# A change to a kernel

A Trainium2 kernel in raw Bass. Each change is traced through the code before it is run; then its result is given, and at the end why.

## The inputs

From the reference program:

~~~python
D_MODEL = 1024
BATCH = 1
SEQ = 256
DEPTH = 1
D_MIX = D_MODEL
HEAD_DIM = 64
RET_WIDTH = D_MIX // 2
SB_WIDTH = D_MIX - RET_WIDTH
N_RET_HEADS = RET_WIDTH // HEAD_DIM
N_SB_HEADS = SB_WIDTH // HEAD_DIM
RET_CHUNK = 128
SB_BLOCK = 128
ROPE_BASE = 10000.0
IN_COLS = 4 * RET_WIDTH + 3 * SB_WIDTH
N_KEYS = 128
N_EXPERTS = N_KEYS * N_KEYS
PEER_HEADS = 8
PEER_TOPK = 16
PEER_QDIM = 256
PEER_HALF = PEER_QDIM // 2
PEER_BLOCK = 128
EPS = 1e-6
N_ATTN_HEADS = 8
N_KV_GROUPS = 2
HEADS_PER_GROUP = N_ATTN_HEADS // N_KV_GROUPS
ATTN_WIDTH = N_ATTN_HEADS * HEAD_DIM
CONV_WIDTH = D_MODEL - ATTN_WIDTH
KV_WIDTH = N_KV_GROUPS * HEAD_DIM
N_BRANCH = 3
CMP_BLOCK = 32
CMP_STRIDE = 16
CMP_HIDDEN = 4 * HEAD_DIM
SEL_BLOCK = 64
SEL_TOPK = 16
WINDOW = 512
Q_BLOCK = 128
CONV_K = 3
D_FF = 4 * D_MODEL
IN_WIDTH = ATTN_WIDTH + 6 * KV_WIDTH + N_BRANCH * N_ATTN_HEADS + 3 * CONV_WIDTH
NEG = -1e30
FORCE_BONUS = 1e4
_drawn_inputs = setup_inputs
def setup_inputs(seed=0):
    out = dict(first_inputs(seed))
    for name, value in second_inputs(seed + 1).items():
        if name != "x":
            out[name + "_2"] = value
    return out
def setup_inputs(seed=0):
    import zlib
    import numpy as np
    out = dict(_drawn_inputs(seed))
    spreads = {}
    factors = {'g_mix_norm_2': 3.368,
     'g_q_2': 8.0,
     'g_k_2': 8.0,
     'b_cmp1_2': 8.0,
     'b_cmp2_2': 38.911,
     'g_out_2': 4.856,
     'g_ffn_norm_2': 4.425}
    for name, (base, spread) in spreads.items():
        noise = np.random.default_rng([zlib.crc32(name.encode()), seed]).standard_normal(out[name].shape)
        drawn = base * np.exp(spread * noise) if base else spread * noise
        out[name] = __import__('jax').numpy.asarray(drawn.astype(out[name].dtype))
    for name, factor in factors.items():
        out[name] = (out[name] * factor).astype(out[name].dtype)
    return out
~~~

## The kernel

This version passes the check below. Parts that the changes do not touch are left out, as marked.

~~~python
from contextlib import ExitStack
import numpy as np
import concourse.bass as bass
from concourse import mybir
ALU = mybir.AluOpType
ACT = mybir.ActivationFunctionType
AX = mybir.AxisListType
F32 = mybir.dt.float32
F32R = mybir.dt.float32r
U32 = mybir.dt.uint32
I32 = mybir.dt.int32
P = 128
NB = 2
T = NB * P
D = 1024
KC = D // P
# ... lines 17 to 19 left out
CHUNK = 512
# ... lines 21 to 23 left out
RING = 2
# ... lines 25 to 41 left out
R = NH // NG
ZW = 2840
DFF = 4096
# ... lines 45 to 51 left out
C3 = float(np.float32(TWO_PI - C1 - np.float64(np.float32(TWO_PI - C1))))
FAR = -1e32
CONST = {}
def constants():
# ... lines 56 to 64 stand in the diff
    for b in range(NB):
        t = b * P + i
        far = t[:, None] - np.arange(T)[None, :]
        dist[:, b] = np.where(far >= 0, -far, FAR)
# ... lines 69 to 76 left out
    at, out = 0, []
    for name, a in parts.items():
        a = np.asarray(a, np.float32).reshape(P, -1)
        CONST[name] = (at, at + a.shape[1])
# ... lines 81 to 83 left out
def decay_table():
# ... lines 85 to 87 left out
    table = np.empty((P, 2, NH, P))
    for h in range(NH):
        table[:, 0, h] = np.where(rel >= 0, np.exp(log_g[h] * np.maximum(rel, 0)), 0)
        table[:, 1, h] = np.exp(log_g[h] * (P + rel))
# ... lines 92 to 101 stand in the diff
    + [("wq", j, "act") for j in range(4)] + [("dn", j, "act") for j in range(LEAD)]
    + [x for j in range(STEPS) for x in ([("dn", j + LEAD, "act")] if j + LEAD < STEPS else []) + [("ex", j, None)]]
    + [("win2", j, "act") for j in range(6)] + [("cmp", j, None) for j in range(2)]
# ... lines 105 to 108 left out
NTH = {(k, j): n for n, (k, j, _) in enumerate(STREAM)}
# ... lines 110 to 124 left out
class Chain:
    def __init__(self, eng, sem):
        self.eng, self.sem, self.n = eng, sem, 0
    def __call__(self, ins):
        self.n += 1
        ins.then_inc(self.sem, 1)
        self.eng.wait_ge(self.sem, self.n)
    def restart(self):
        self.eng.sem_clear(self.sem)
        self.n = 0
def two_blocks(nc, a, out, stop=None):
    ctx = ExitStack()
    with ctx:
        def sb(name, shape, dt=F32):
            return ctx.enter_context(nc.sbuf_tensor(name, shape, dt))
        def sem(name):
            return ctx.enter_context(nc.semaphore(name))
        n_const = a["const"].shape[1]
        const = sb("const", [P, n_const])
        x_tok = sb("x_tok", [P, NB, D])
        h_tok = sb("h_tok", [P, NB, D])
        hT_hi = sb("hT_hi", [P, KC, T], F32R)
        hT_lo = sb("hT_lo", [P, KC, T], F32R)
        pages = sb("pages", [P, 4 * D])
# ... lines 149 to 155 stand in the diff
        w_hi = sb("w_hi", [P, PARTS, PART], F32R)
# ... lines 157 to 162 stand in the diff
        cbias = sb("cbias", [P, 2, 2])
        w2 = sb("w2", [P, 2, 2, HD])
        b2 = sb("b2", [1, 2, HD])
        topi = sb("topi", [P, NB, 2, PK], U32)
# ... lines 167 to 181 left out
        arena = sb("arena", [P, 16384])
        ps = ctx.enter_context(nc.psum_tensor("ps", [P, 8, 512], F32))
        psf = ps[:, :, :].rearrange("p b n -> p (b n)")
        def con(name, *dims):
            lo, hi = CONST[name]
            v = const[:, lo:hi]
            return v
        ident, ones = con("ident"), con("ones")
        PAGES = [pages[:, k * D:(k + 1) * D] for k in range(4)]
        GATE1, GATE2 = late[:, 512:512 + D], PAGES[3]
        proj = arena[:, 0:NB * 3584].rearrange("p (b n) -> p b n", b=NB)
        qT = arena[:, 7168:8192].rearrange("p (c t) -> p c t", c=4)
        kT = arena[:, 8192:9216].rearrange("p (c t) -> p c t", c=4)
        tiles = arena[:, 9216:15360].rearrange("p (k n) -> p k n", k=4)
        ada_places = [pages[:, :], arena[:, 0:4096], arena[:, 4096:8192], arena[:, 8192:12288]]
        trig = arena[:, 15360:15488].rearrange("p (f b n) -> p f b n", f=2, b=NB)
# ... lines 198 to 203 stand in the diff
        def heads(v):
            return v.rearrange("p b (h d) -> p b h d", d=HD)
# ... lines 206 to 256 left out
        ld_ident, ld_const, ld_x, ld_pos, ld_c, ld_gain, ld_early, ld_keys, ld_gates, ld_late, ld_cmp = (
            sem(s) for s in ("ld_ident", "ld_const", "ld_x", "ld_pos", "ld_c", "ld_gain", "ld_early", "ld_keys", "ld_gates",
                             "ld_late", "ld_cmp"))
        ada_in = [sem(f"ada_in{k}") for k in range(ADA_FIRST)]
        w_in_slot = [sem(f"w_in_slot{k}") for k in range(RING)]
        w_used = sem("w_used")
        split_hi = sem("split_hi")
        split_lo = sem("split_lo")
        split_lo_pool = sem("split_lo_pool")
# ... lines 266 to 272 stand in the diff
        late_free ksum zrms zstd kv_ready kv_copied blk_ready hdn hdn_out kcmp kvar kstd kcn_ready vcmp_out kct_copied
        s_done s_max p_ready p_masked p_sum pt_done pt_out o_done o_out cs_done c_max c_exp c_ready c_tr c_out co_done co_out
        u_ready u_shifted conv_out fvar fstd relu_done u2_ready fin x_out stored choose0 choose1""".split()
        S = {n: sem(n) for n in names}
# ... lines 277 to 279 left out
        def emptied_count(kind, j):
            return EMPTIED[NTH[kind, j]][2]
        def pair(kind, j):
# ... lines 283 to 290 stand in the diff
                eng.wait_ge(w_used, RAW_BEFORE[n + 1])
            else:
                eng.wait_ge(parts_used, SPLIT_BEFORE[n + 1])
        def slot_left(eng, n):
            if STREAM[n][0] in RAW:
                eng.wait_ge(w_used, RAW_BEFORE[n + 1])
            elif n in BY_POOL:
                eng.wait_ge(split_lo_pool, SPLIT_BEFORE[n + 1] - POOL0)
            else:
                eng.wait_ge(split_lo, rests(SPLIT_BEFORE[n + 1]))
# ... lines 301 to 304 left out
        def part_of(kind, raw, u, cols=CHUNK):
# ... lines 306 to 309 left out
        def split_part(kind, v, u, cols=CHUNK):
# ... lines 311 to 315 left out
        def column(v, first):
# ... lines 317 to 342 left out
            return not isinstance(i, int) or i + LEAD < STEPS
        @block.sync
# ... lines 345 to 357 stand in the diff
            def weights(n):
                kind, j, _ = STREAM[n]
                slot = wring[:, n % RING, :]
                if n >= RING:
                    slot_left(sp, n - RING)
                cols = slice(j * CHUNK, (j + 1) * CHUNK)
                if kind == "dn":
                    src, dst = a["peer_down"][j * P:(j + 1) * P, :], slot
                elif kind == "cmp":
                    src = a["w_cmp1"][j].rearrange("(m p) n -> p m n", p=P)
                    dst = slot.rearrange("p (m n) -> p m n", n=CF)
                elif kind == "down":
                    src = a["w_down"][cols, :].rearrange("(f p) n -> p f n", p=P)
                    dst = slot.rearrange("p (f n) -> p f n", n=D)
                else:
                    w = a[{"win": "w_in", "wout": "w_out", "wq": "w_query", "win2": "w_in2",
                           "wo": "w_o", "up": "w_up"}[kind]]
                    last = min((j + 1) * CHUNK, w.shape[1])
                    src = w[:, j * CHUNK:last].rearrange("(k p) n -> p k n", p=P)
                    dst = slot.rearrange("p (k n) -> p k n", k=KC)[:, :, 0:last - j * CHUNK]
                sp.dma_start(dst, src).then_inc(w_in_slot[n % RING], 16)
            for j in range(ADA_FIRST):
                ada_weights(j)
            sp.dma_start(gains[:, :, :], a["gains"]).then_inc(ld_gain, 16)
            for n in range(RING):
                weights(n)
            sp.dma_start(const[:, hi:], a["const"][:, hi:]).then_inc(ld_const, 16)
            sp.dma_start(posi[:, :], a["positions"].rearrange("(b p) -> p b", p=P),
                         allow_slow_non_contiguous=True).then_inc(ld_pos, 16)
            sp.dma_start(spare[:, :], a["decay"]).then_inc(ld_early, 16)
            sp.dma_start(rgain, a["ret_gain"].partition_broadcast(P)).then_inc(ld_early, 16)
            for k, name in enumerate(("sb_q", "sb_k", "sb_out", "g_q")):
                sp.dma_start(small[:, k, :], a[name].partition_broadcast(P)).then_inc(ld_early, 16)
            sp.dma_start(small[:, 4:7, :].rearrange("p k d -> p (k d)"),
                         a["g_k"].partition_broadcast(P)).then_inc(ld_early, 16)
            sp.dma_start(peT[:, :, :], a["pe"]).then_inc(ld_cmp, 16)
# ... lines 394 to 403 stand in the diff
            sp.dma_start(keys.rearrange("p c n -> p (c n)"), a["keys"]).then_inc(ld_keys, 16)
            for n in range(NTH["wq", RING], down_next):
                weights(n)
            def expert_slots(i, k):
                down, up = slot_parts(i)
                if has_down(i):
# ... lines 410 to 412 left out
                    elif k == 0:
                        slot_left(sp, down_next - RING)
                        sp.wait_ge(split_lo, rests(down - PARTS))
                    else:
                        sp.wait_ge(split_lo, rests(down - PARTS))
# ... lines 418 to 422 left out
                sp.wait_ge(split_lo, rests(up - PARTS))
# ... lines 424 to 430 left out
            sp.wait_ge(S["late_free"], 1)
            sp.dma_start(late[:, 0:3 * HW], a["conv_w"].partition_broadcast(P)).then_inc(ld_late, 16)
            for n in range(first_late + RING, len(STREAM)):
                weights(n)
            for b in range(NB):
                sp.wait_ge(S["x_out"], b + 1)
                sp.dma_start(out[b * P:(b + 1) * P, :], x_tok[:, b, :]).then_inc(S["stored"], 16)
            sp.wait_ge(S["stored"], 16 * NB)
        @block.tensor
        def _(pe):
            def slot(n, inner):
                pe.wait_ge(w_in_slot[n % RING], 16 * (n // RING + 1))
                return wring[:, n % RING, :].rearrange("p (k n) -> p k n", n=inner)
            def free_banks(n):
                place = EMPTIED[n][0]
                if STREAM[n][0] == "win":
                    if place:
                        pe.wait_ge(emptied_by["act"], place)
                    return 0
                if place >= 2:
# ... lines 451 to 464 stand in the diff
                else:
                    pe.wait_ge(split_lo, rests(SPLIT_BEFORE[n] + u + 1))
            def token_part(kind, u, bank, cols):
                hi, lo = (split_part(kind, v, u, cols) for v in (w_hi, w_lo))
# ... lines 469 to 477 left out
            def column_part(bank, u):
                hi, lo = (v[:, u, :].rearrange("p (k n) -> p k n", n=P) for v in (w_hi, w_lo))
# ... lines 480 to 485 left out
            def row_part(u, first, last):
                hi, lo = (v[:, u, :].rearrange("p (s n) -> p s n", n=512) for v in (w_hi, w_lo))
# ... lines 488 to 495 left out
            def by_tokens(kind, j, rounds=None):
                n = NTH[kind, j]
                bank = free_banks(n)
# ... lines 499 to 503 left out
            def by_columns(kind, j):
                n = NTH[kind, j]
                bank = free_banks(n)
# ... lines 507 to 509 left out
            def turn_round(src, what):
# ... lines 511 to 514 left out
                mm.then_inc(S["tr_done"], 1)
            def turn_h(count, src, scale=lambda b, k: b):
                for b in range(NB):
                    pe.wait_ge(S["h_ready"], count - 1 + b)
                    for k in range(KC):
                        at = 4 * 512 + k * T + b * P
                        mm = pe.matmul(psf[:, at:at + P], src(b, k), diag[:, scale(b, k), :], start=True, stop=True)
                        if b == 1 and k % 4 == 3:
# ... lines 523 to 534 stand in the diff
                pe.wait_ge(S["tr_copied_act"], r)
                pe.wait_ge(S["tr_copied_dve"], r)
            def head_scores(bank, b4):
                for n, (jb, ib) in enumerate(PAIRS):
                    for c in range(4):
                        lo = HD * b4
# ... lines 541 to 552 left out
            def log_stays(b4):
                ls = tiles[:, 2 * b4 + 1, :].rearrange("p (k n) -> p k n", k=3)
                pe.wait_ge(S["sb_ls"], b4 + 1)
                pe.matmul(ps[:, 4, :], con("after"), ls[:, 0, :], start=True, stop=True)
                pe.matmul(ps[:, 5, :], con("after"), ls[:, 1, :], start=True, stop=False)
                pe.matmul(ps[:, 5, :], ones, ls[:, 2, :], start=False, stop=True)
# ... lines 559 to 591 stand in the diff
            turn_round(lambda k, b: h_tok[:, b, k * P:(k + 1) * P], KC)
# ... lines 593 to 615 stand in the diff
                        mm = pe.transpose(psf[:, at:at + P], proj[:, b, k * P:(k + 1) * P], ident)
# ... lines 617 to 623 stand in the diff
                h_stands(3, half)
            def key_scores(j):
                pe.wait_ge(emptied_by["act"], emptied_count("wq", j))
                if j >= 2:
                    pe.wait_ge(S["sub_out"], j - 1)
                for b in range(NB):
                    for i in range(4):
                        mm = pe.matmul(ps[:, 4 + 2 * (j % 2) + b, i * NKEY:(i + 1) * NKEY],
                                       qryT[:, 4 * j + i, b * P:(b + 1) * P], keys[:, 4 * j + i, :], start=True, stop=True)
                mm.then_inc(S["sub_done"], 1)
            by_columns("wq", 0)
# ... lines 635 to 640 stand in the diff
            for j in range(1, LEAD - 1):
                by_columns("dn", j)
# ... lines 643 to 648 left out
            with pe.Fori(0, T // (2 * OB * OT)) as turn:
                for q in range(2 * OB):
                    pe.wait_ge(S["onehot_ready"], turn * (2 * OB) + (q + 1))
                    if q % 2 == 0:
                        pe.wait_ge(S["spread_out"], turn * OB + (q // 2 + 1))
# ... lines 654 to 662 left out
            def expert_products(i, k):
                down, up = slot_parts(i)
                if has_down(i):
                    pe.wait_ge(emptied_by["act"], i + (out_next - 2))
# ... lines 667 to 691 left out
            pe.wait_ge(emptied_by["act"], emptied_count("win2", 5))
# ... lines 693 to 702 left out
            def scores(i):
                br, lo = i // 2, HD * (i % 2)
# ... lines 705 to 710 left out
            def weigh(i):
                br, pt, bank = i // 2, ptile[:, i % 2, :], bank_set(i)
                pe.wait_ge(S["p_ready"], i + 1)
                for n, (jb, ib) in enumerate(PAIRS):
                    for r in range(R):
                        lo = r * P if ib == 0 else 512 + r * T + jb * P
# ... lines 717 to 752 left out
            for b in range(NB):
                for h in range(NH):
                    lo, g = HD * (h % 2), h // R
# ... lines 756 to 786 left out
            last = DFF // CHUNK - 1
# ... lines 788 to 796 left out
        def _(act):
            own = Chain(act, act_own)
            def squares(b0, width, view, row):
                for b in range(NB):
                    act.activation(view(b)[1], view(b)[0], ACT.Square,
                                   accum_out=st[:, row, b0 + b:b0 + b + 1]).then_inc(S["sumsq"], 1)
            def add_squares(j, wait, count, junk):
                act.wait_ge(S[wait], count)
                cols = slice(j * CHUNK, (j + 1) * CHUNK)
                for b in range(NB):
                    act.activation(junk[:, b, 0:CHUNK], x_tok[:, b, cols], ACT.Square,
                                   accum_out=st[:, 0, NB * j + b:NB * j + b + 1]).then_inc(S["sumsq"], 1)
            def root(cols, src, dst, wait, count, done):
                act.wait_ge(S[wait], count)
                rows = (cols + 15) // 16
                cols = min(cols, 16)
                act.activation(st[:, dst:dst + rows, 0:cols], st[:, src:src + rows, 0:cols], ACT.Sqrt)\
                    .then_inc(S[done], 1)
            def split(kind, j, acts=None, last=None):
                n = NTH[kind, j]
                act.wait_ge(w_in_slot[n % RING], 16 * (n // RING + 1))
                for u in range(PARTS):
                    if acts is not None:
                        if last is not None:
                            act.wait_ge(parts_used, SPLIT_BEFORE[last] + u + 1)
                        act.copy(a_hi[:, u, :], acts[:, u, :]).then_inc(S["a_hi_ready"], 1)
                    if SPLIT_BEFORE[n]:
                        act.wait_ge(parts_used, SPLIT_BEFORE[n] + u + 1 - PARTS)
                    act.copy(split_part(kind, w_hi, u, width(kind, j)),
                             part_of(kind, wring[:, n % RING, :], u, width(kind, j))).then_inc(split_hi, 1)
            def h_round(r, order=(0, 1), gain=None, full=0):
                for n, half in enumerate(order):
                    cols = slice(half * 4, half * 4 + 4)
                    if full:
                        act.wait_ge(S["h_scaled"], full - 1 + n)
                        ins = act.copy(hT_hi[:, cols, :], h_full[:, cols, :])
                    else:
                        act.wait_ge(S["h_turned"], 2 * r - 1 + n)
# ... lines 835 to 842 left out
            def copy_round(r, dst):
                act.wait_ge(S["tr_done"], r)
                act.copy(dst, psf[:, 4 * 512:6 * 512]).then_inc(S["tr_copied_act"], 1)
# ... lines 846 to 852 stand in the diff
            root(NB, 1, 2, "var", 1, "std")
            h_round(1, full=2)
            split("win", S_Q)
# ... lines 856 to 869 left out
            act.wait_ge(S["angles"], 1)
            act.activation(trig[:, :, :, :], turns, ACT.Sin).then_inc(S["trig_ready"], 1)
# ... lines 872 to 888 left out
            copy_round(2, qT.rearrange("p c t -> p (c t)"))
            split("wout", 0)
# ... lines 891 to 899 stand in the diff
            for j in range(2):
                if j == 1:
                    split("wq", 0)
# ... lines 903 to 905 left out
            def take_scores(j):
                bank = 4 + 2 * (j % 2)
                act.wait_ge(S["sub_done"], j + 1)
                act.copy(score[:, :, 2 * j:2 * j + 2, :].rearrange("p b h n -> p b (h n)"), ps[:, bank:bank + 2, :])\
                    .then_inc(S["sub_out"], 1)
            for j in range(4):
                split(*(("wq", j + 1) if j < 3 else ("dn", 0)))
# ... lines 913 to 918 stand in the diff
                b0 = 2 * ((EMPTIED[down0][0] + k) % 2)
                act.activation(acts[k % LEAD].rearrange("p f t -> p (f t)"), psf[:, b0 * 512:b0 * 512 + 1024],
                               ACT.Gelu).then_inc(emptied_by["act"], 1)
# ... lines 922 to 941 left out
            with act.Fori(0, T // (4 * TT)) as turn:
                for q in range(4):
                    group, e, u = turn * 4 + q, q % 2, q // 2
                    if e == 0:
                        act.wait_ge(gates_stored[u], turn * 16 + 16)
                    act.wait_ge(S["onehot_used"], turn * 8 + (OB + 2 * q + 2))
                    at = (4 + 2 * e) * 512
                    act.copy(spread[u][:, :, e * TT:(e + 1) * TT],
                             psf[:, at:at + TT * NKEY].rearrange("p (t n) -> p n t", n=NKEY)).then_inc(S["spread_out"], 1)
# ... lines 951 to 954 left out
            def expert_split(i, k, up, parts, last_up=None):
                par, landed = ring_turn(i, up)
                act.wait_ge(w_in_slot[par], landed)
                for u in range(PARTS):
                    if last_up is not None:
                        act.wait_ge(parts_used, last_up + (u + 1))
                        act.copy(a_hi[:, u, :], acts[k][:, u, :]).then_inc(S["a_hi_ready"], 1)
                    act.wait_ge(parts_used, parts + (u + 1 - PARTS))
                    act.copy(w_hi[:, u, :], wring[:, par, u * PART:(u + 1) * PART]).then_inc(split_hi, 1)
# ... lines 964 to 980 left out
            for b in range(NB):
                act.wait_ge(S["x2_ready"], b + 1)
                act.activation(ptile[:, b, 0:D], x_tok[:, b, :], ACT.Square, accum_out=st[:, 0, b:b + 1])\
                    .then_inc(S["sumsq"], 1)
# ... lines 985 to 1025 left out
            def exp_batch(i):
                act.wait_ge(S["s_max"], i + 1)
                for b in range(NB):
                    for r in range(R):
                        lo, n = (r * P, P) if b == 0 else (512 + r * T, T)
# ... lines 1031 to 1080 left out
        def _(pool):
# ... lines 1082 to 1094 left out
            for n in BY_POOL:
                for u in range(PARTS):
                    pool.wait_ge(split_hi, SPLIT_BEFORE[n] + u + 1)
                    hi, lo = (split_part(STREAM[n][0], v, u) for v in (w_hi, w_lo))
# ... lines 1099 to 1133 left out
        def _(dve):
            own = Chain(dve, dve_own)
            def rstd(turn, n, width):
                dve.tensor_scalar(st[:, 1, 0:n], st[:, 0, 0:n], 1.0 / width, EPS, ALU.mult, ALU.add)\
                    .then_inc(S["var"], 1)
                dve.wait_ge(S["std"], turn)
                own(dve.reciprocal(st[:, 3, 0:n], st[:, 2, 0:n]))
            def copy_round(r, dst):
                dve.wait_ge(S["tr_done"], r)
                dve.tensor_copy(dst, psf[:, 6 * 512:8 * 512]).then_inc(S["tr_copied_dve"], 1)
            def split(kind, j, acts=None, step=None, parts=range(PARTS)):
                n = NTH[kind, j]
                for u in parts:
# ... lines 1147 to 1149 left out
                    hi, lo = (split_part(kind, v, u, width(kind, j)) for v in (w_hi, w_lo))
                    dve.tensor_tensor(lo, part_of(kind, wring[:, n % RING, :], u, width(kind, j)), hi, ALU.subtract)\
                        .then_inc(split_lo, 1)
            def h_round(r, order=(0, 1), gain=None, shift=None):
                if shift is not None:
                    for half in range(2):
                        dve.wait_ge(S["h_turned"], 2 * r - 1 + half)
# ... lines 1157 to 1159 left out
                        ins.then_inc(S["h_scaled"], 1)
                for n, half in enumerate(order):
                    cols = slice(half * 4, half * 4 + 4)
# ... lines 1163 to 1173 left out
                    ins.then_inc(S["h_split"], 1)
# ... lines 1175 to 1182 left out
            def scales(turn, n, width, sums, halves=False):
                dve.wait_ge(S["sumsq"], sums)
                if halves:
                    own(dve.tensor_tensor(st[:, 0, 0:n], st[:, 0, 0:n], st[:, 0, n:2 * n], ALU.add))
                rstd(turn, n, width)
                for b in range(NB):
                    for k in range(b, n, NB):
                        ins = dve.tensor_scalar(diag[:, k, :], ident, st[:, 3, k:k + 1], None, ALU.mult)
# ... lines 1191 to 1207 stand in the diff
            dve.wait_ge(ld_const, 16)
            own(dve.tensor_copy(posf[:, :], posi[:, :]))
# ... lines 1210 to 1224 left out
            ins.then_inc(S["angles"], 1)
# ... lines 1226 to 1242 left out
            def sb_weights(b4):
                t = tiles[:, 2 * b4, :]
                dve.wait_ge(S["sb_cum"], b4 + 1)
                dve.tensor_tensor(t, t, psf[:, 4 * 512:7 * 512], ALU.add).then_inc(S["sb_logw"], 1)
# ... lines 1247 to 1254 left out
            split("win", S_K)
            sq_, sk_ = (heads(proj[:, :, (4 + k) * HW:(5 + k) * HW]) for k in range(2))
# ... lines 1257 to 1262 stand in the diff
            split("win", R_Q)
            dve.wait_ge(emptied_by["act"], emptied_count("win", S_K))
            head_sums(5, sk_, flat)
            dve.tensor_scalar(st[:, 4:6, :], st[:, 4:6, :], 1.0 / HD, EPS, ALU.mult, ALU.add).then_inc(S["var_s"], 1)
# ... lines 1267 to 1280 stand in the diff
            dve.wait_ge(S["rot_ready"], 2)
            for b4 in range(2):
# ... lines 1283 to 1289 left out
            dve.tensor_scalar(st[:, 5, :], st[:, 5, :], 1.0 / HD, EPS, ALU.mult, ALU.add).then_inc(S["var_s"], 1)
# ... lines 1291 to 1309 left out
            dve.wait_ge(S["ret_y_out"], 2)
            ysum = st[:, 4, :].rearrange("p (b h) -> p b h", b=NB)
# ... lines 1312 to 1318 stand in the diff
            own(dve.reciprocal(st[:, 8, :], st[:, 6, :]))
            own(dve.tensor_tensor(yr, yr, over_heads(8), ALU.mult))
# ... lines 1321 to 1324 left out
            h_round(2, (1, 0))
            split("wout", 1)
# ... lines 1327 to 1332 stand in the diff
                gated = tiles[:, 0, 0:1024].rearrange("p (b n) -> p b n", b=NB)
                own(dve.tensor_tensor(gated, ps[:, b0:b0 + 2, :],
                                      GATE1[:, cols].unsqueeze(1).to_broadcast([P, NB, CHUNK]), ALU.mult))
                own(dve.tensor_tensor(x_tok[:, :, cols], x_tok[:, :, cols], gated, ALU.add))
                dve.sem_inc(emptied_by["dve"], 1)
                dve.sem_inc(S["x1_ready"], 1)
            scales(2, NB, D, 6, halves=True)
# ... lines 1340 to 1345 stand in the diff
                def __call__(self, op):
                    for b in range(NB):
# ... lines 1348 to 1363 left out
            with dve.Fori(0, PH // 2) as turn:
                dve.wait_ge(S["sub_out"], turn + 1)
# ... lines 1366 to 1483 left out
            for v in range(2):
                for hi in range(2):
                    win = kvA[:, v, :, :].rearrange("p g (n m two) -> p two m g n", two=2, m=8)
# ... lines 1487 to 1509 left out
            def bias_batch(i):
# ... lines 1511 to 1514 left out
                lo, hi = CONST["dist"]
# ... lines 1516 to 1559 left out
            def compressed_scores():
                dve.wait_ge(S["cs_done"], 1)
                lo, hi = CONST["cdist"]
# ... lines 1563 to 1571 left out
            def compressed_weights():
                lo, hi = CONST["cmask"]
# ... lines 1574 to 1604 left out
            for j in range(2):
                if j == 1:
                    split("up", 0, parts=range(PARTS - 1))
                b0, cols = pair("wo", j), slice(j * CHUNK, (j + 1) * CHUNK)
                stands(dve, "wo", j)
                own(dve.tensor_tensor(x_tok[:, :, cols], x_tok[:, :, cols], ps[:, b0:b0 + 2, :], ALU.add))
                dve.sem_inc(emptied_by["dve"], 1)
# ... lines 1612 to 1615 left out
            for j in range(DFF // CHUNK + 1):
# ... lines 1617 to 1620 left out
                if j < DFF // CHUNK:
                    t = uT[:, j % 2, :, :].rearrange("p f t -> p (f t)")
                    dve.wait_ge(emptied_by["act"], emptied_count("up", j))
# ... lines 1624 to 1628 left out
def kernel(**inputs):
    from concourse import bacc
    from concourse.bass_utils import run_bass_kernel_spmd
    def of(name):
        return np.asarray(inputs[name])
    def put(a):
        return np.ascontiguousarray(a)
    arrays = {
        "x": of("x")[0],
        "c": of("c").reshape(KC, P).T,
# ... lines 1639 to 1644 stand in the diff
        "ret_gain": of("ret_norm_gain")[0],
        "sb_q": of("sb_q_gain")[0],
        "sb_k": of("sb_k_gain")[0],
# ... lines 1648 to 1676 left out
~~~

## The check

Each version is built for the chip and then run in the instruction-level simulator with its race detector on. The run must end, and the outputs must be finite and agree with the reference within bounds. A version can fail by a data race, a semaphore race, a deadlock, NaN or inf, wrong values, a read of memory that it has not written, or a refusal by the build. The simulator fills memory that was never written with NaN and refuses most reads of bytes that still belong to an earlier tile.

## Change 1, to the kernel above

~~~diff
--- before.py
+++ after.py
@@ -56,9 +56,9 @@
     i = np.arange(P)
     parts = {
         "ident": np.eye(P),
+        "ones": np.ones((P, P)),
         "after": i[:, None] > i[None, :],
         "before": i[:, None] < i[None, :],
-        "ones": np.ones((P, P)),
     }
     dist = np.empty((P, NB, T))
     cdist = np.empty((P, NB, CSTEP))
@@ -92,10 +92,13 @@
     return (table * HD ** -0.5).astype(np.float32).reshape(P, -1)
 R_Q, R_K, R_V, R_G, S_Q, S_K, S_V = range(7)
 WIN = (S_Q, S_K, R_Q, R_K, S_V, R_V, R_G)
-ADA = 12
 ADA_FIRST = 4
-M_SHIFT, M_SCALE, M_GATE = 0, KC, 2 * KC
-M_SHIFT2, M_SCALE2, M_GATE2 = 3 * KC, 4 * KC, 5 * KC
+ADA_SECOND = (6, 7, 8, 9)
+ADA_GATE1 = (4, 5)
+ADA_GATE2 = (10, 11)
+ADA = ADA_SECOND + ADA_GATE1 + ADA_GATE2
+GROUPS = CHUNK // P
+M_SHIFT, M_SCALE, M_SHIFT2, M_SCALE2 = 0, KC, 3 * KC, 4 * KC
 G_1, G_2, G_MIX, G_OUT, G_FFN = range(5)
 STREAM = (
     [("win", j, "act") for j in WIN] + [("wout", j, "dve") for j in range(2)]
@@ -149,7 +152,7 @@
         spare = sb("spare", [P, 2 * D])
         late = sb("late", [P, 1536])
         diag = sb("diag", [P, 4, P])
-        modc = sb("modc", [P, 6 * KC])
+        modc = sb("modc", [P, 5 * KC])
         gains = sb("gains", [P, 5, KC])
         small = sb("small", [P, 7, HD])
         wring = sb("wring", [P, RING, SLOT])
@@ -157,6 +160,7 @@
         w_lo = sb("w_lo", [P, PARTS, PART], F32R)
         csilu = sb("csilu", [P, 2, KC])
         adab = sb("adab", [P, 6 * KC])
+        adab_rows = sb("adab_rows", [12, CHUNK])
         posi = sb("posi", [P, NB], I32)
         posf = sb("posf", [P, NB])
         st = sb("st", [P, 10, 16])
@@ -198,6 +202,7 @@
         ang = late[:, 512:576].rearrange("p (b n) -> p b n", b=NB)
         turns = late[:, 576:704].rearrange("p (f b n) -> p f b n", f=2, b=NB)
         ang2 = late[:, 704:832].rearrange("p (f b n) -> p f b n", f=2, b=NB)
+        ada_sum = arena[:, 15488:16000]
         rot = [late[:, 512 + k * 512:1024 + k * 512].rearrange("p (h d) -> p h d", d=HD // 2) for k in range(2)]
         decay = spare[:, :].rearrange("p (k h i) -> p k h i", k=2, h=NH)
         rgain = late[:, 0:HW]
@@ -266,7 +271,7 @@
         parts_used = sem("parts_used")
         emptied_by = {"act": sem("emptied_by_act"), "dve": sem("emptied_by_dve")}
         dve_own, act_own, pool_own = sem("dve_own"), sem("act_own"), sem("pool_own")
-        names = """silu_c h_scaled ada_used mod_ready gate_rows gate_out sumsq var std h_ready h_turned h_split tr_done tr_copied_act tr_copied_dve angles trig_ready
+        names = """silu_c h_scaled ada_summed ada_used mod_ready gate_out sumsq var std h_ready h_turned h_split tr_done tr_copied_act tr_copied_dve angles trig_ready
         rot_ready ret_scores ret_decayed ret_y ret_y_out ret_gate var_s std_s sbq_ready sb_z sb_abs sb_exp sb_L sb_ls sb_cum
         sb_logw sb_w sb_y sb_y_out y_ready x1_ready qry_ready sub_done sub_out
         tr_hi a_hi_ready a_lo_ready score_max exp_done sel_ready sel_turned cur_ready onehot_raw onehot_ready onehot_used spread_out weighed x2_ready
@@ -283,8 +288,13 @@
             return 0 if kind == "win" else 2 * (EMPTIED[NTH[kind, j]][0] % 2)
         def ada_landed(eng, j):
             first = j < ADA_FIRST
-            eng.wait_ge(ada_in[j if first else 0], 16 if first else 16 * (j - ADA_FIRST + 2))
-            return ada_places[j if first else 0]
+            eng.wait_ge(ada_in[j if first else 0], 16 if first else 16 * (ADA.index(j) + 2))
+            return ada_places[j if first else 0].rearrange("p (k n) -> p k n", n=CHUNK)
+        sum_place = {j: ada_places[j][:, 0:CHUNK] for j in range(ADA_FIRST)}
+        sum_place.update({j: ada_sum for j in ADA_SECOND})
+        sum_place.update({j: spare[:, D + n * CHUNK:D + (n + 1) * CHUNK] for n, j in enumerate(ADA_GATE2)})
+        def summed(j):
+            return list(sum_place).index(j) + 1
         def stands(eng, kind, j):
             n = NTH[kind, j]
             if kind in RAW:
@@ -345,13 +355,18 @@
         def _(sp):
             sp.dma_start(csilu[:, 0, :], a["c"]).then_inc(ld_c, 16)
             sp.dma_start(adab[:, :], a["ada_b"]).then_inc(ld_c, 16)
-            lo, hi = CONST["ident"]
-            sp.dma_start(const[:, lo:hi], a["const"][:, lo:hi]).then_inc(ld_ident, 16)
+            sp.dma_start(adab_rows[:, :], a["ada_b_rows"]).then_inc(ld_c, 16)
+            hi = CONST["ones"][1]
+            sp.dma_start(const[:, 0:hi], a["const"][:, 0:hi]).then_inc(ld_ident, 16)
             sp.dma_start(x_tok[:, :, :], a["x"].rearrange("(b p) n -> p b n", p=P)).then_inc(ld_x, 16)
             def ada_weights(j):
                 first = j < ADA_FIRST
                 if not first:
-                    sp.wait_ge(S["ada_used"], 1 if j == ADA_FIRST else j)
+                    n = ADA.index(j)
+                    if n and ADA[n - 1] in sum_place:
+                        sp.wait_ge(S["ada_summed"], summed(ADA[n - 1]))
+                    else:
+                        sp.wait_ge(S["ada_used"], ADA_FIRST + n if n else 1)
                 sp.dma_start(ada_places[j if first else 0].rearrange("p (k n) -> p k n", k=KC),
                              a["ada_w"][:, j * CHUNK:(j + 1) * CHUNK].rearrange("(k p) n -> p k n", p=P))\
                     .then_inc(ada_in[j if first else 0], 16)
@@ -394,10 +409,10 @@
             sp.dma_start(cbias[:, :, :], a["b_cmp1"]).then_inc(ld_cmp, 16)
             sp.dma_start(w2[:, :, :, :], a["w_cmp2"].rearrange("v (f p) d -> p v f d", p=P)).then_inc(ld_cmp, 16)
             sp.dma_start(b2[:, :, :], a["b_cmp2"]).then_inc(ld_cmp, 16)
-            ada_weights(ADA_FIRST)
+            ada_weights(ADA[0])
             for n in range(len(WIN)):
                 weights(n + RING)
-                ada_weights(ADA_FIRST + 1 + n)
+                ada_weights(ADA[n + 1])
             for n in range(len(WIN) + RING, NTH["wq", RING]):
                 weights(n)
             sp.wait_ge(S["h_ready"], 4)
@@ -451,14 +466,26 @@
                     who, count = BY_PLACE[place - 2]
                     pe.wait_ge(emptied_by[who], count)
                 return 2 * (place % 2)
-            def ada(j):
-                w = ada_landed(pe, j).rearrange("p (k n) -> p k n", n=CHUNK)
-                for g in range(CHUNK // P):
-                    at = 3 * 512 + CHUNK // P * j + g
-                    for k in range(KC):
-                        mm = pe.matmul(psf[:, at:at + 1], w[:, k, g * P:(g + 1) * P], csilu[:, 1, k:k + 1],
-                                       start=(k == 0), stop=(k == KC - 1))
+            def ada_columns(j):
+                pe.wait_ge(S["ada_summed"], summed(j))
+                for g in range(GROUPS):
+                    at = 3 * 512 + GROUPS * j + g
+                    mm = pe.matmul(psf[:, at:at + 1], sum_place[j][:, g * P:(g + 1) * P], ones[:, 0:1],
+                                   start=True, stop=True)
                 mm.then_inc(S["ada_used"], 1)
+            def ada_bias(j, bank):
+                pe.matmul(ps[:, bank, :], ident[0:12, j:j + 1].to_broadcast([12, P]), adab_rows[:, :],
+                          start=False, stop=True).then_inc(S["ada_used"], 1)
+            def ada_gate1(j, bank):
+                w = ada_landed(pe, j)
+                for k in range(KC):
+                    pe.matmul(ps[:, bank, :], csilu[:, 1, k:k + 1].to_broadcast([P, P]), w[:, k, :],
+                              start=(k == 0), stop=False)
+                ada_bias(j, bank)
+            def ada_gate2(j, bank):
+                pe.wait_ge(S["ada_summed"], summed(j))
+                pe.matmul(ps[:, bank, :], ones, sum_place[j], start=True, stop=False)
+                ada_bias(j, bank)
             def split_landed(n, u):
                 if n in BY_POOL:
                     pe.wait_ge(split_lo_pool, SPLIT_BEFORE[n] - POOL0 + u + 1)
@@ -523,12 +550,6 @@
                             mm.then_inc(S["h_turned"], 1)
             def turn_x(count):
                 turn_h(count, lambda b, k: x_tok[:, b, k * P:(k + 1) * P])
-            def gate_row(column, bank):
-                for k in range(KC):
-                    at = bank * 512 + k * P
-                    mm = pe.matmul(psf[:, at:at + P], modc[:, column + k:column + k + 1].to_broadcast([P, P]), ident,
-                                   start=True, stop=True)
-                mm.then_inc(S["gate_rows"], 1)
             def h_stands(rounds, half):
                 pe.wait_ge(S["h_split"], 2 * rounds - 1 + half)
             def copied(r):
@@ -559,33 +580,29 @@
                 pe.matmul(ps[:, 6, :], con("after"), ls[:, 2, :], start=True, stop=True).then_inc(S["sb_cum"], 1)
             pe.wait_ge(ld_ident, 16)
             turn_x(2)
-            pe.wait_ge(S["silu_c"], 1)
             for j in range(ADA_FIRST):
-                ada(j)
+                ada_columns(j)
             by_tokens("win", S_Q, 1)
-            ada(4)
             by_tokens("win", S_K)
-            ada(5)
             by_tokens("win", R_Q)
             pe.wait_ge(S["sbq_ready"], 2)
             turn_round(lambda k, b: proj[:, b, (4 * HW + k * P):(4 * HW + (k + 1) * P)], KC)
-            ada(6)
+            ada_columns(6)
             copied(1)
             head_scores(4, 0).then_inc(S["sb_z"], 1)
             by_tokens("win", R_K)
             pe.wait_ge(ld_const, 16)
             log_stays(0)
-            ada(7)
+            ada_columns(7)
             pe.wait_ge(S["sb_logw"], 1)
             head_scores(4, 1).then_inc(S["sb_z"], 1)
             by_tokens("win", S_V)
             log_stays(1)
-            ada(8)
+            ada_columns(8)
             by_tokens("win", R_V)
             for b4 in range(2):
                 pe.wait_ge(S["sb_w"], b4 + 1)
                 head_values((7, 2)[b4], tiles[:, 2 * b4, :], proj[:, :, 6 * HW:7 * HW], b4).then_inc(S["sb_y"], 1)
-            ada(9)
             pe.wait_ge(S["rot_ready"], 2)
             pe.wait_ge(S["sb_logw"], 2)
             pe.wait_ge(S["sb_y_out"], 2)
@@ -593,23 +610,20 @@
             by_tokens("win", R_G)
             copied(2)
             head_scores(4, 0).then_inc(S["ret_scores"], 1)
-            ada(10)
+            ada_columns(9)
+            pe.wait_ge(ld_c, 48)
+            pe.wait_ge(emptied_by["act"], emptied_count("win", R_G))
+            ada_gate1(4, 0)
             pe.wait_ge(S["ret_decayed"], 1)
             head_scores(4, 1).then_inc(S["ret_scores"], 1)
             head_values(7, tiles[:, 0, :], proj[:, :, 2 * HW:3 * HW], 0).then_inc(S["ret_y"], 1)
             pe.wait_ge(S["ret_decayed"], 2)
             head_values(2, tiles[:, 1, :], proj[:, :, 2 * HW:3 * HW], 1).then_inc(S["ret_y"], 1)
-            ada(11)
-            pe.wait_ge(S["mod_ready"], 2)
-            gate_row(M_GATE, 4)
-            pe.wait_ge(emptied_by["act"], emptied_count("win", R_G))
-            gate_row(M_GATE2, 0)
+            ada_gate1(5, 1)
             for half in (1, 0):
                 pe.wait_ge(S["y_ready"], 2 - half)
                 if half == 1:
                     pe.wait_ge(S["ret_y_out"], 2)
-                else:
-                    pe.wait_ge(S["gate_out"], 1)
                 for k in range(4 * half, 4 * half + 4):
                     for b in range(NB):
                         at = 4 * 512 + k * T + b * P
@@ -617,7 +631,7 @@
                 mm.then_inc(S["h_turned"], 1)
             h_stands(2, 1)
             by_tokens("wout", 0)
-            pe.wait_ge(S["gate_out"], 2)
+            pe.wait_ge(S["gate_out"], 1)
             by_tokens("wout", 1)
             turn_x(4)
             for half in range(2):
@@ -635,6 +649,11 @@
             pe.wait_ge(ld_keys, 16)
             for j in range(1, 4):
                 by_columns("wq", j)
+                if j == 1:
+                    for n, k in enumerate(ADA_GATE2):
+                        ada_gate2(k, 6 + n)
+                if j == 2:
+                    pe.wait_ge(S["gate_out"], 2)
                 key_scores(j - 1)
             by_columns("dn", 0)
             key_scores(3)
@@ -846,7 +865,7 @@
             def empty(kind, j, dst, src, func=ACT.Copy, bias=0.0):
                 stands(act, kind, j)
                 act.activation(dst, src, func, bias=bias).then_inc(emptied_by["act"], 1)
-            act.wait_ge(ld_c, 32)
+            act.wait_ge(ld_c, 48)
             act.activation(csilu[:, 1, :], csilu[:, 0, :], ACT.Silu).then_inc(S["silu_c"], 1)
             act.wait_ge(ld_x, 16)
             squares(0, D, lambda b: (x_tok[:, b, :], h_tok[:, b, :]), 0)
@@ -891,9 +910,8 @@
             take_win(R_G)
             act.wait_ge(emptied_by["act"], emptied_count("win", R_G))
             act.activation(proj[:, :, 3 * HW:4 * HW], proj[:, :, 3 * HW:4 * HW], ACT.Silu).then_inc(S["ret_gate"], 1)
-            for n, (gate_n, bank) in enumerate(((GATE1, 4), (GATE2, 0))):
-                act.wait_ge(S["gate_rows"], n + 1)
-                act.copy(gate_n, psf[:, bank * 512:bank * 512 + D]).then_inc(S["gate_out"], 1)
+            act.wait_ge(S["ada_used"], ADA_FIRST + ADA.index(ADA_GATE1[-1]) + 1)
+            act.copy(GATE1, psf[:, 0:D]).then_inc(S["gate_out"], 1)
             root(16, 4, 6, "var_s", 3, "std_s")
             h_round(2, (1, 0))
             split("wout", 1)
@@ -913,6 +931,9 @@
                 b0 = pair("wq", j)
                 empty("wq", j, qryT[:, 4 * j:4 * j + 4, :].rearrange("p c t -> p (c t)"),
                       psf[:, b0 * 512:b0 * 512 + 1024])
+                if j == 1:
+                    act.wait_ge(S["ada_used"], ADA_FIRST + len(ADA))
+                    act.copy(GATE2, psf[:, 6 * 512:6 * 512 + D]).then_inc(S["gate_out"], 1)
                 if j >= 1:
                     take_scores(j - 1)
             def down_gelu(k):
@@ -1191,17 +1212,31 @@
                     ins.then_inc(S["h_ready"], 1)
             dve.wait_ge(ld_ident, 16)
             scales(1, NB, D, 2)
-            def modulation(turn, first, last, scale, which):
-                cols = slice(first, last)
-                dve.wait_ge(S["ada_used"], last // (CHUNK // P))
+            def modulation(turn, used, first, scale, which):
+                cols = slice(first, first + 2 * KC)
+                dve.wait_ge(S["ada_used"], used)
                 own(dve.tensor_tensor(modc[:, cols], ps[:, 3, cols], adab[:, cols], ALU.add))
                 cols = slice(scale, scale + KC)
                 dve.scalar_tensor_tensor(modc[:, cols], modc[:, cols], 1.0, gains[:, which, :], ALU.add, ALU.mult)\
                     .then_inc(S["mod_ready"], 1)
                 dve.wait_ge(S["mod_ready"], turn)
-            dve.wait_ge(ld_c, 32)
+            def sum_rows(j):
+                if j in ADA_SECOND[1:]:
+                    dve.wait_ge(S["ada_used"], ADA_FIRST + ADA_SECOND.index(j))
+                w, s = ada_landed(dve, j), csilu[:, 1, :]
+                own(dve.tensor_scalar(w[:, 0, :], w[:, 0, :], s[:, 0:1], None, ALU.mult))
+                for k in range(1, KC):
+                    ins = dve.scalar_tensor_tensor(w[:, 0, :] if k < KC - 1 else sum_place[j], w[:, k, :], s[:, k:k + 1],
+                                                   w[:, 0, :], ALU.mult, ALU.add)
+                    if k < KC - 1:
+                        own(ins)
+                ins.then_inc(S["ada_summed"], 1)
+            dve.wait_ge(S["silu_c"], 1)
+            for j in range(ADA_FIRST):
+                sum_rows(j)
+            dve.wait_ge(ld_c, 48)
             dve.wait_ge(ld_gain, 16)
-            modulation(1, 0, M_GATE, M_SCALE, G_1)
+            modulation(1, ADA_FIRST, M_SHIFT, M_SCALE, G_1)
             h_round(1, gain=column(modc, M_SCALE), shift=column(modc, M_SHIFT))
             split("win", S_Q)
             dve.wait_ge(ld_pos, 16)
@@ -1257,6 +1292,7 @@
             flat = tiles[:, 2, 0:1024].rearrange("p (b h d) -> p b h d", b=NB, d=HD)
             dve.wait_ge(emptied_by["act"], emptied_count("win", S_Q))
             head_sums(4, sq_, flat)
+            sum_rows(6)
             dve.wait_ge(ld_early, 112)
             own(dve.tensor_scalar(small[:, 0, :], small[:, 0, :], HD ** -0.5, None, ALU.mult))
             own(dve.tensor_scalar(small[:, 3, :], small[:, 3, :], HD ** -0.5, None, ALU.mult))
@@ -1267,14 +1303,17 @@
             sb_norms()
             split("win", R_K)
             copy_round(1, kT.rearrange("p c t -> p (c t)"))
+            sum_rows(7)
             sb_logs(0)
             split("win", S_V)
             sb_weights(0)
             sb_mask(0)
+            sum_rows(8)
             sb_logs(1)
             split("win", R_V)
             sb_weights(1)
             sb_mask(1)
+            sum_rows(9)
             split("win", R_G)
             ys, yr = heads(proj[:, :, HW:2 * HW]), heads(proj[:, :, 0:HW])
             sqr = tiles[:, 3, 0:1024].rearrange("p (b h d) -> p b h d", b=NB, d=HD)
@@ -1312,7 +1351,7 @@
             own(dve.tensor_reduce(ysum, yr, AX.X, ALU.add))
             own(dve.tensor_scalar(st[:, 4, :], st[:, 4, :], 1.0 / HD, None, ALU.mult))
             own(dve.tensor_tensor(yr, yr, over_heads(4), ALU.subtract))
-            modulation(2, M_GATE, 6 * KC, M_SCALE2, G_2)
+            modulation(2, ADA_FIRST + len(ADA_SECOND), M_SHIFT2, M_SCALE2, G_2)
             head_sums(4, yr, sqr)
             dve.tensor_scalar(st[:, 4, :], st[:, 4, :], 1.0 / HD, EPS, ALU.mult, ALU.add).then_inc(S["var_s"], 1)
             dve.wait_ge(S["std_s"], 3)
@@ -1327,6 +1366,7 @@
             dve.wait_ge(S["gate_out"], 1)
             for j in range(2):
                 if j == 1:
+                    sum_rows(10)
                     split("wq", 0, parts=range(PARTS - 1))
                 b0, cols = pair("wout", j), slice(j * CHUNK, (j + 1) * CHUNK)
                 stands(dve, "wout", j)
@@ -1340,6 +1380,7 @@
             split("wq", 0, parts=range(PARTS - 1, PARTS))
             h_round(3, gain=column(modc, M_SCALE2), shift=column(modc, M_SHIFT2))
             split("wq", 1)
+            sum_rows(11)
             class TwoChains:
                 def __init__(self):
                     self.sems, self.n = [S["choose0"], S["choose1"]], 0
@@ -1639,6 +1680,7 @@
         "positions": of("positions")[0],
         "ada_w": of("ada_w")[0],
         "ada_b": of("ada_b").reshape(6 * KC, P).T,
+        "ada_b_rows": of("ada_b").reshape(12, CHUNK),
         "gains": np.stack([of(name)[0].reshape(KC, P).T for name in
                            ("norm1_gain", "norm2_gain", "g_mix_norm_2", "g_out_2", "g_ffn_norm_2")], axis=1),
         "w_in": of("w_in")[0],
~~~

### Trace

1. The hunks in order.
   - Constants: "ones" moves next to "ident".
   - ADA becomes a tuple, (6,7,8,9)+(4,5)+(10,11).
   - `modc` shrinks to 40 columns, `adab_rows` [12,512] is new, and `ada_sum` is arena 15488:16000.
   - Semaphores: `ada_summed` is added and `gate_rows` dropped.
   - `ada_landed`, `sum_place` and `summed` are renumbered.
   - sync: a third `ld_c` DMA, ident+ones on `ld_ident`, new waits in `ada_weights`, new load order.
   - PE: `ada_columns` (bank 3), `ada_gate1` (banks 0, 1), `ada_gate2` (banks 6, 7), and `gate_row` removed.
   - ACT: `ld_c` 48, GATE1 copied from banks 0-1, GATE2 from banks 6-7 during wq.
   - DVE: `sum_rows` at ten places, new `modulation` arguments.
   - Host: `ada_b_rows`.

2. Constants. `hi = CONST["ones"][1]` = 256, so `ld_ident` covers ident 0:128 and ones 128:256. The later `const[:, hi:]` starts at 256. PE waits `ld_ident` before `ada_columns`. Closed.

3. First four sums. Is `w[:, 0, :]` safe as an accumulator? Seven instructions are wrapped in `own`, and the last, k=7, writes `sum_place[j]`, the same 512 columns for j<4, and increments `ada_summed`. PE waits `summed(j)` = 1..4. The Trainium skill (VectorE page) says that a same-engine read-after-write needs a semaphore; `own` supplies it for every step. DVE waits `silu_c` first, and PE inherits that order through `ada_summed`, so the dropped PE wait on `silu_c` is covered.

4. Bank 3. `ada_columns` writes column 4j+g: j=0..3 gives 0..15, j=6..9 gives 24..39. `modulation(1, 4, 0, ...)` reads 0:16 and `modulation(2, 8, 24, ...)` reads 24:40. PE writes bank 3 again for j=6 only after `ada_summed` 5, which DVE gives after modulation 1 has completed. No collision between them.

5. `ada_sum` reuse. `sum_rows(7)` waits `ada_used` 5, `sum_rows(8)` 6 and `sum_rows(9)` 7. PE order is 0,1,2,3,6,7,8,9, so these mean that 6, 7 and 8 were consumed. The counts hold.

6. Operands of the gate matmuls. `csilu[:, 1, k:k+1].to_broadcast([P, P])` against w[:,k,:] sums over partitions and gives each row the gate values. The bias uses 12 partitions on both sides, and ident column j picks row j. One bank holds 512 fp32. `ld_c` 48 covers `adab_rows`. Values are right as written.

7. sync order, by hand. Stream: win entries are n=0..6 in WIN order (R_G is n=6), wout 0 is n=7, wout 1 is n=8. The start loads n=0,1, then `ada_weights(6)` waits `ada_used` 1. Loop trips:
   - n=0: weights(2), ada 7, waits `ada_summed` 5.
   - n=1: weights(3), ada 8, waits 6.
   - n=2: weights(4), ada 9, waits 7.
   - n=3: weights(5), ada 4, waits 8.
   - n=4: weights(6), ada 5; `ADA[4]` = 4 is not in `sum_place`, so `ada_used` >= 4+5 = 9.
   - n=5: weights(7), ada 10, waits `ada_used` 10.
   - n=6: weights(8), ada 11, waits `ada_summed` 9.

8. Can trips 0 to 3 block? `sum_rows(6)` precedes split R_Q, and weights(2) is issued before ada 7. `sum_rows(7)` follows split R_K with weights(3) issued. `sum_rows(8)` follows split S_V with weights(4) issued. `sum_rows(9)` follows split R_V with weights(5) issued. PE supplies `ada_used` 5..7 at the matching places. These run through.

9. Trip 4. Who brings `ada_used` to 9? The increments are four first ones, then 6, 7, 8, 9 (count 8), then `ada_gate1(4, 0)` (count 9). On PE it stands behind
   `pe.wait_ge(emptied_by["act"], emptied_count("win", R_G))`.
   So sync cannot issue ada 5, nor anything behind it, until ACT has emptied R_G.

10. When does ACT empty R_G? The ACT lines in order are
   `copy_round(2, qT...)`, `split("wout", 0)`, then `take_win(R_G)` at the head of the next hunk, line 891, directly after. `split("wout", 0)` begins with
   `act.wait_ge(w_in_slot[n % RING], 16 * (n // RING + 1))`
   with n=7: slot 1, value 16*4 = 64. Slot 1 is filled by n=1,3,5,7, one 16 each; 48 is all that exists before weights(7). weights(7) is issued in trip 5, after the trip 4 wait.

11. The cycle: sync waits for `ada_used` 9; that needs PE `ada_gate1(4, 0)`; that needs ACT `take_win(R_G)`; that stands behind ACT's `split("wout", 0)`; that needs weights(7), which stands behind sync's wait. Does anything break it? Could weights(7) come from another place? The later loop starts at len(WIN)+RING = 9, and the initial one covers 0 and 1, so no. Could the emptied count for R_G be met by six earlier ones? R_G is last of seven win entries, all marked "act", and ACT itself waits for the same count after `take_win(R_G)`. The body of `take_win` is left out, but its call stands behind the blocked split whatever it holds.

12. Was this cycle absent before? In the old order trip 4 loaded ada 9 and waited `ada_used` 9, supplied by `ada(8)` before `by_tokens("win", R_V)`, with no dependence on R_G being emptied. Trip 5 loaded ada 10 after `ada(9)`, ahead of R_G too. The old wait for R_G on PE came just before `gate_row(M_GATE2, 0)`, after `ada(11)`. The new placement creates the dependence.

13. Remaining places, briefly. Bank 0-1 reuse by wout 1 is guarded by `gate_out` 1; banks 6-7 by `gate_out` 2 before `key_scores(1)`. `sum_rows(10)` and `sum_rows(11)` write spare 1024:2048; the placement of `keys` and `h_full` is left out, so a clash there is undecided. All of that lies after the cycle.

14. Forecast: the four-way wait among sync, PE and ACT does not depend on timing and comes before any later risk. Nothing earlier shows a race or a wrong value. The run is expected to stop with ACT at `w_in_slot[1]` >= 64, PE at the R_G count and sync at `ada_used` >= 9.

Verdict before the run: it deadlocks (chance of passing: 3 in 100).

### Result

The version deadlocked.

~~~text
DeadlockException: Deadlock detected!
simulate(): machine quiescent with 29 timeline(s) still parked — deadlock:
  core 0 I-6623: parked on SemWait { wait: SyncWait { sync_type: semaphore, id: 116, ant_name: Some("w_in_slot1"), wait_mode: sem_ge_imm, wait_value: Some(64), wait_reg: None }, receive_overhead_ns: 4 }
  core 0 I-8013: parked on SemWait { wait: SyncWait { sync_type: semaphore, id: 118, ant_name: Some("split_hi"), wait_mode: sem_ge_imm, wait_value: Some(45), wait_reg: None }, receive_overhead_ns: 35 }
  core 0 I-8493: parked on SemWait { wait: SyncWait { sync_type: semaphore, id: 118, ant_name: Some("split_hi"), wait_mode: sem_ge_imm, wait_value: Some(29), wait_reg: None }, receive_overhead_ns: 7 }
[cut]
~~~

## Trying a fix

Steps 9 to 11 found this cycle. I-6623, parked on `w_in_slot1` at 64, is ACT's split of wout 0, waiting for `weights(7)`; `split_hi` at 29 is that split's first part. The message is cut. The last three `ada_weights` calls must follow the weight loads.

~~~diff
--- before.py
+++ after.py
@@ -413,5 +413,8 @@
             for n in range(len(WIN)):
                 weights(n + RING)
-                ada_weights(ADA[n + 1])
+                if n < len(ADA_SECOND):
+                    ada_weights(ADA[n + 1])
+            for j in ADA[len(ADA_SECOND) + 1:]:
+                ada_weights(j)
             for n in range(len(WIN) + RING, NTH["wq", RING]):
                 weights(n)
~~~

Pieces 7, 8, 9 and 4 keep their trips; 5, 10 and 11 follow in `ADA` order, so their counts hold. `weights(7)` and `weights(8)` need only the splits of R_V and R_G, so ACT can empty R_G and `ada_used` reaches 9. The `weights(9)` call still follows piece 11, whose wait `sum_rows(10)` meets without wq. The main risk is a hidden overlap of `keys`, whose place is left out, with the upper half of `spare` or with `pages`. Chance of passing: 66 in 100.

The patched version passed the check.

The run confirms that moving the calls breaks the ring; it was not run on a chip. The patch cures the fault. "The last three `ada_weights` calls must follow the weight loads" is too strong: piece 5 had to follow `weights(7)`, with 10 and 11 behind it, and 11 behind `weights(8)` too. Piece 5 gives up its place ahead of `weights(7)` and `weights(8)`; issuing it between them would also do. Reading 29 as the first part guesses the left-out `PARTS`.

## Why change 1 failed

The rule that decides the case, from the code: an in-order queue must not wait for an event that needs its own later load. Before the change, every `ada_used` wait ahead of `weights(7)` was met by PE work that did not need R_G emptied. The Trainium skill's page on debugging hangs lists unsatisfiable semaphore waits as a cause of hangs, so a chip would hang too (not run).

The trace in hindsight. The trace's forecast was right. Steps 9 to 11 decided it.

Step 1 says "`sum_rows` at ten places": seven call sites are printed, making ten calls. It also says that `sum_place` and `summed` are renumbered: the diff adds both as new, and only `ada_landed` existed before. Step 14 says "four-way wait among sync, PE and ACT": the ring has three members.

Step 13's bank claim for wout 1 rests on the unprinted `EMPTIED` values. Step 14's values for PE and sync are not in the cut message.

Step 13 left open whether `keys` or `h_full` clashes with the sums in `spare`. The patched version keeps those sums and passed the check, so the simulator found no such clash there, nor the overlap with `pages` that the try's forecast feared.

To carry over. When loads on an in-order DMA queue are reordered or given new waits, or the work that meets their waits is moved, follow each wait to the instruction that increments it, and check that nothing ahead of that instruction, on any engine, needs a load standing later in the same queue.
